# A change to a kernel

A Trainium2 kernel in Tile. Each change is traced through the code before it is run; then its result is given, and at the end why.

## The inputs

From the reference program:

~~~python
D_MODEL = 1024
BATCH = 1
SEQ = 2048
DEPTH = 1
D_MIX = D_MODEL
HEAD_DIM = 64
RWKV_WIDTH = D_MIX // 2
SB_WIDTH = D_MIX - RWKV_WIDTH
RWKV_HEADS = RWKV_WIDTH // HEAD_DIM
SB_HEADS = SB_WIDTH // HEAD_DIM
DECAY_LORA = 64
ICLR_LORA = 64
SHIFT_COLS = 3 * RWKV_WIDTH + DECAY_LORA + ICLR_LORA
RWKV_COLS = SHIFT_COLS + RWKV_WIDTH
SB_COLS = 4 * SB_WIDTH
IN_COLS = RWKV_COLS + SB_COLS
Q_BLOCK = 128
NORM_EPS = 1e-6
GN_EPS = 64e-5
kernel_name = "hymba_rwkv7_stickbreaking_adaln"
_drawn_inputs = setup_inputs
def setup_inputs(seed: int = 0) -> dict:
    key = jax.random.key(seed)
    ks = jax.random.split(key, 20)
    nrm = lambda k, shape, s: s * jax.random.normal(k, shape, jnp.float32)
    return {
        "x": nrm(ks[0], (BATCH, SEQ, D_MODEL), 1.0),
        "c": nrm(ks[1], (BATCH, D_MODEL), 1.0),
        "norm_g": 1.0 + nrm(ks[2], (DEPTH, D_MODEL), 0.05),
        "ada_w": nrm(ks[3], (DEPTH, D_MODEL, 3 * D_MODEL), 0.5 * D_MODEL ** -0.5),
        "ada_b": nrm(ks[4], (DEPTH, 3 * D_MODEL), 0.02),
        "w_in": nrm(ks[5], (DEPTH, D_MODEL, IN_COLS), D_MODEL ** -0.5),
        "w_out": nrm(ks[6], (DEPTH, D_MIX, D_MODEL), D_MIX ** -0.5),
        "tshift_mu": jax.random.uniform(ks[7], (DEPTH, SHIFT_COLS), jnp.float32),
        "decay_w0": jax.random.uniform(ks[8], (DEPTH, RWKV_WIDTH), jnp.float32, minval=-4.0, maxval=1.0),
        "decay_w2": nrm(ks[9], (DEPTH, DECAY_LORA, RWKV_WIDTH), 0.5 * DECAY_LORA ** -0.5),
        "iclr_a0": nrm(ks[10], (DEPTH, RWKV_WIDTH), 0.5),
        "iclr_a2": nrm(ks[11], (DEPTH, ICLR_LORA, RWKV_WIDTH), 0.5 * ICLR_LORA ** -0.5),
        "k_k": 0.85 + nrm(ks[12], (DEPTH, RWKV_WIDTH), 0.05),
        "k_a": 1.0 + nrm(ks[13], (DEPTH, RWKV_WIDTH), 0.05),
        "r_k": nrm(ks[14], (DEPTH, RWKV_HEADS, HEAD_DIM), 0.1),
        "rwkv_ln_w": 1.0 + nrm(ks[15], (DEPTH, RWKV_WIDTH), 0.05),
        "rwkv_ln_b": nrm(ks[16], (DEPTH, RWKV_WIDTH), 0.02),
        "sb_norm_g": 1.0 + nrm(ks[17], (DEPTH, SB_WIDTH), 0.05),
        "final_g": 1.0 + nrm(ks[18], (D_MODEL,), 0.05),
    }
def setup_inputs(seed=0):
    import zlib
    import numpy as np
    out = dict(_drawn_inputs(seed))
    spreads = {}
    factors = {'norm_g': 2.99,
     'ada_b': 3.179,
     'decay_w2': 5.08,
     'k_k': 64.0,
     'k_a': 5.847,
     'rwkv_ln_w': 33.825,
     'rwkv_ln_b': 64.0,
     'sb_norm_g': 34.506}
    for name, (base, spread) in spreads.items():
        noise = np.random.default_rng([zlib.crc32(name.encode()), seed]).standard_normal(out[name].shape)
        drawn = base * np.exp(spread * noise) if base else spread * noise
        out[name] = __import__('jax').numpy.asarray(drawn.astype(out[name].dtype))
    for name, factor in factors.items():
        out[name] = (out[name] * factor).astype(out[name].dtype)
    return out
~~~

## The kernel

This version passes the check below. Parts that the changes do not touch are left out, as marked.

~~~python
import math
from contextlib import ExitStack, contextmanager, nullcontext
import concourse.bass as bass
from concourse import mybir
from concourse.masks import make_identity
F32 = mybir.dt.float32
F32R = mybir.dt.float32r
F16 = mybir.dt.float16
BF16 = mybir.dt.bfloat16
I32 = mybir.dt.int32
AF = mybir.ActivationFunctionType
ALU = mybir.AluOpType
AX = mybir.AxisListType
PSUM = bass.MemoryType.PSUM
DRAM = bass.MemoryType.DRAM
P = 128
D = 1024
KB = D // P
TB = 512
NEG_E = -math.exp(-0.5)
def _bc(ap, shape):
    return ap.to_broadcast(shape)
def _side(*jobs):
    jobs = [[g, 0.0, float(t)] for g, t in jobs]
    while jobs:
        j = min(jobs, key=lambda x: x[1] / x[2])
        try:
            c = next(j[0])
        except StopIteration:
            jobs.remove(j)
            continue
        j[1] += c
        yield c
def _prio(tc, gen, off):
    while True:
        with tc.high_priority(off):
            try:
                c = next(gen)
            except StopIteration:
                return
        yield c
def _merge(*jobs):
    _run(_side(*jobs))
def _run(gen):
    for _ in gen:
        pass
class _Slots:
    def __init__(self, nc, base, words, used, bufs):
        self.nc, self.base, self.words, self.used, self.bufs = nc, base, words, used, bufs
        self.rings, self.made = {}, {}
    def tile(self, shape, dtype, name, tag=None, bufs=None):
        tag = tag or name
        n = self.bufs if bufs is None else bufs
        ring = self.rings.setdefault(tag, [[], 0])
        size = math.prod(shape[1:]) * (2 if dtype in (F16, BF16) else 4)
        if len(ring[0]) < n:
            ring[0].append(self.used[0])
            self.used[0] += -(-size // 32) * 32
            assert self.used[0] <= 4 * self.words
        o = ring[0][ring[1] % n]
        ring[1] += 1
        key = (o, str(dtype), tuple(shape))
        if key not in self.made:
            self.made[key] = self.nc.alloc_sbuf_tensor_at(f"kept_{name}{o}", shape, dtype, offset=self.base + o)
        t = self.made[key]
        return t[tuple(slice(None) for _ in shape)]
def trunk(nc, a, out):
    import concourse.tile as tile
    ctx = ExitStack()
    PE, V, A, G, DMA = nc.tensor, nc.vector, nc.scalar, nc.gpsimd, nc.sync
    S = a["x"].shape[1]
    NB = S // TB
# ... lines 73 to 75 left out
    words = 23848
    ctx.enter_context(nc.sbuf_tensor("kept", [P, words], F32))
    used = [0]
    cp, hp, wp = (_Slots(nc, base, words, used, n) for n in (1, max(NB, 4), 5))
    def dram(name, shape):
        return nc.dram_tensor(name, shape, F32, kind="Internal").ap()
    stage = ExitStack()
    tc = stage.enter_context(tile.TileContext(nc, schedule_with_timeline_sim=True, name="attention"))
    sm = stage.enter_context(tc.tile_pool(name="small", bufs=2))
    pp = stage.enter_context(tc.tile_pool(name="ps", bufs=2, space=PSUM))
    NM = [2, 2, 2]
    def mm_ps(name="mm"):
        return pp.tile([P, TB], F32, tag="mm", bufs=NM[0], name=name)
    def z_ps(name="z"):
        return pp.tile([P, TB], F32, tag="z", bufs=NM[1], name=name)
    def tr_ps(name="tr"):
        return pp.tile([P, TB], F32, tag="tr", bufs=NM[2], name=name)
    def av_ps(name="av"):
        return pp.tile([P, TB], F32, tag="av", bufs=1, name=name)
    ident = cp.tile([P, P], F32, name="ident")
    make_identity(nc, ident)
    ones = cp.tile([P, P], F32, name="ones")
    G.memset(ones, 1.0)
    mhalf = cp.tile([P, 8], F32, name="mhalf")
    G.memset(mhalf, -0.5)
    id2 = cp.tile([P, 64], F32, name="id2")
    V.tensor_copy(out=id2[0:64], in_=ident[0:64, 0:64])
    V.tensor_copy(out=id2[64:128], in_=ident[64:128, 64:128])
    crow = cp.tile([8, P], F32, name="crow")
    DMA.dma_start(out=crow, in_=a["c"][0].rearrange("(r c) -> r c", c=P))
    vecs = [("ng", a["norm_g"], 0, 8), ("bsc", a["ada_b"], D, 8),
            ("bsh", a["ada_b"], 0, 8), ("mu", a["tshift_mu"], 0, 13), ("w0", a["decay_w0"], 0, 4),
# ... lines 108 to 111 left out
    cps = tr_ps("cps")
    PE.transpose(cps[:, 0:8], crow, ident[0:8, 0:8])
    cact = cp.tile([P, 8], F32, name="cact")
    A.activation(out=cact, in_=cps[:, 0:8], func=AF.Sigmoid)
    V.tensor_tensor(out=cact, in0=cact, in1=cps[:, 0:8], op=ALU.mult)
    rows = cp.tile([P, P], F32, name="rows")
    col = {}
    r0 = 0
    for i, (nm, ap, off, n) in enumerate(vecs):
        src = ap.rearrange("o h n -> o (h n)") if len(ap.shape) == 3 else ap
        A.dma_start(out=rows[r0:r0 + n], in_=src[0, off:off + n * P].rearrange("(r c) -> r c", c=P))
        col[nm] = r0
        r0 += n
    pv_ps = tr_ps()
    PE.transpose(pv_ps[:, 0:nrow], rows[0:nrow], ident[0:nrow, 0:nrow])
    pv = cp.tile([P, nrow], F32, name="pv")
    V.tensor_copy(out=pv, in_=pv_ps[:, 0:nrow])
    def vec(nm, n=1, o=0):
        return pv[:, col[nm] + o:col[nm] + o + n]
    w0h = cp.tile([P, 4], F32, name="w0h")
    V.tensor_scalar(out=w0h, in0=vec("w0", 4), scalar1=0.5, scalar2=None, op0=ALU.mult)
    a0h = cp.tile([P, 4], F32, name="a0h")
    V.tensor_scalar(out=a0h, in0=vec("a0", 4), scalar1=0.5, scalar2=None, op0=ALU.mult)
    kah = cp.tile([P, 4], F32, name="kah")
    V.tensor_scalar(out=kah, in0=vec("ka", 4), scalar1=0.5, scalar2=None, op0=ALU.mult)
    kam = cp.tile([P, 4], F32, name="kam")
    V.tensor_scalar(out=kam, in0=vec("ka", 4), scalar1=-0.5, scalar2=1.0, op0=ALU.mult, op1=ALU.add)
    nkk = cp.tile([P, 4], F32, name="nkk")
    V.tensor_scalar(out=nkk, in0=vec("kk", 4), scalar1=-1.0, scalar2=None, op0=ALU.mult)
    mu1 = cp.tile([P, 13], F32, name="mu1")
# ... lines 142 to 144 left out
    def load_x(b):
        xs = []
        for i in range(4):
            xt = xp_.tile([P, D], F32, tag="xa", name="xt")
            DMA.dma_start(out=xt, in_=x2[b * TB + i * P:b * TB + (i + 1) * P])
            xs.append(xt)
        xblk[b] = xs
    sbk = stage.enter_context(ExitStack())
    kp = sbk.enter_context(tc.tile_pool(name="kv", bufs=1))
    xctx = ExitStack()
    xp_ = xctx.enter_context(tc.tile_pool(name="xp", bufs=10))
    def ada_rows(e, k):
        ad = xp_.tile([P, D], F32, tag="xa", name="ad")
        DMA.dma_start(out=ad, in_=ada_w[k * P:(k + 1) * P, e * D:(e + 1) * D])
        return ad
    macc = [None, None]
    def mod_row(e, k):
        ad = ada_rows(e, k)
        if k == 0:
            V.tensor_scalar(out=macc[e], in0=ad, scalar1=cact[:, 0:1], scalar2=None, op0=ALU.mult)
        else:
            V.scalar_tensor_tensor(out=macc[e], in0=ad, scalar=cact[:, k:k + 1], in1=macc[e],
                                   op0=ALU.mult, op1=ALU.add)
    mod = tr_ps("mod")
    for e in range(2):
        mrow = [f("mrow") for f in ((z_ps, z_ps) if e == 0 else (mm_ps, mm_ps))]
        for k in range(KB):
            ad = ada_rows(e, k)
            for i in range(2):
                PE.matmul(mrow[i][0:1], cact[:, k:k + 1], ad[:, i * TB:(i + 1) * TB], start=k == 0, stop=k == KB - 1)
        if e == 0:
            load_x(0)
        modr = xp_.tile([P, D], F32, tag="macc", bufs=2, name="modr")
        for i in range(2):
            A.activation(out=modr[0:1, i * TB:(i + 1) * TB], in_=mrow[i][0:1], func=AF.Copy)
        for m in range(8):
            PE.matmul(mod[:, 8 * e + m:8 * e + m + 1], modr[0:1, m * P:(m + 1) * P], ones[0:1, 0:1],
                      start=True, stop=True)
    shift = cp.tile([P, 8], F32, name="shift")
    V.tensor_tensor(out=shift, in0=mod[:, 0:8], in1=vec("bsh", 8), op=ALU.add)
    gk = cp.tile([P, 8], F32, name="gk")
    V.tensor_tensor(out=gk, in0=mod[:, 8:16], in1=vec("bsc", 8), op=ALU.add)
    V.scalar_tensor_tensor(out=gk, in0=gk, scalar=1.0, in1=vec("ng", 8), op0=ALU.add, op1=ALU.mult)
    bnd = cp.tile([P, 8], F32, name="bnd")
    ash = cp.tile([P, 8], F32, name="ash")
# ... lines 190 to 193 left out
    hsc = cp.tile([P, 8], F32, name="hsc")
    V.tensor_scalar(out=hsc.bitcast(I32), in0=bnd.bitcast(I32), scalar1=0x7F800000, scalar2=None,
                    op0=ALU.bitwise_and)
    his = cp.tile([P, 8], F32, name="his")
    V.tensor_scalar(out=his, in0=hsc, scalar1=2.0 ** -14, scalar2=None, op0=ALU.mult)
    V.reciprocal(out=hsc, in_=his)
    gs = cp.tile([P, 8], F32, name="gs")
    V.tensor_tensor(out=gs, in0=gk, in1=hsc, op=ALU.mult)
    shs = cp.tile([P, 8], F32, name="shs")
    V.tensor_tensor(out=shs, in0=shift, in1=hsc, op=ALU.mult)
    hm = cp.tile([P, 2, 64], F32, name="hm")
# ... lines 205 to 207 left out
    hm2 = cp.tile([P, 2], F32, name="hm2")
    V.tensor_copy(out=hm2, in_=hm[:, :, 0])
    xmask = cp.tile([P, 1, 2, 64], F32, name="xmask")
    fmask = cp.tile([P, 1, 64], F32, name="fmask")
    pidx = xp_.tile([P, 64], I32, tag="pidx", bufs=1, name="pidx")
    cidx = xp_.tile([P, 64], I32, tag="cidx", bufs=1, name="cidx")
# ... lines 214 to 221 left out
    def make_h(b):
        xs = xblk[b]
        for xt in xs:
            st6 = sm.tile([P, 2, 6], F32, name="xst6")
            mv = sm.tile([P, 2], F32, name="xmv")
# ... lines 227 to 229 left out
            ss = sm.tile([P, 1], F32, name="ss")
# ... lines 231 to 233 left out
            rs = sm.tile([P, 1], F32, name="rs")
# ... lines 235 to 239 left out
        hh = hp.tile([P, KB, TB], F16, tag="hth", name="hh")
        hl = hp.tile([P, KB, TB], F16, tag="htl", name="hl")
        for k in range(KB):
            tp = tr_ps()
            for i in range(4):
                PE.transpose(tp[:, i * P:(i + 1) * P], xs[i][:, k * P:(k + 1) * P], ident)
            h32 = xp_.tile([P, TB], F32, tag="h32", bufs=3, name="h32")
            A.activation(out=h32, in_=tp, func=AF.Identity, scale=gs[:, k:k + 1], bias=shs[:, k:k + 1])
            A.activation(out=hh[:, k], in_=h32, func=AF.Copy)
            V.tensor_tensor(out=hl[:, k], in0=h32, in1=hh[:, k], op=ALU.subtract)
# ... lines 250 to 252 left out
    W = {}
    SB0 = 2176
    WCOL = {"q": (SB0, None), "k": (SB0 + 512, None), "v": (SB0 + 1024, None), "g": (SB0 + 1536, None),
            "r": (1664, None), "z": (1536, 12), "rr": (0, 0), "rk": (512, 4), "rv": (1024, 8)}
    def w_load(kind, j, early=False):
        c0 = WCOL[kind][0] + j * P
        if early:
            raw = xp_.tile([P, D], F32, tag="xa", name="raw").rearrange("p (k c) -> p k c", k=KB)
        else:
            raw = wp.tile([P, KB, P], F32, tag="raw", bufs=1, name="raw")
        DMA.dma_start(out=raw, in_=w_in[:, c0:c0 + P].rearrange("(k p) c -> p k c", p=P))
        wm = sm.tile([P, KB], F32, name="wm")
        V.tensor_reduce(out=wm, in_=raw, axis=AX.X, op=ALU.max, apply_absolute_value=True)
        V.tensor_tensor(out=wm, in0=wm, in1=his, op=ALU.mult)
        m1 = sm.tile([P, 1], F32, name="m1")
        V.tensor_reduce(out=m1, in_=wm, axis=AX.X, op=ALU.max)
        W[kind, j] = (raw, m1)
    def w_split(kind, j):
        raw, m1 = W[kind, j]
        wh = wp.tile([P, KB, P], F16, tag="wh", name="wh")
        wl = wp.tile([P, KB, P], F16, tag="wl", name="wl")
        dg = wl.rearrange("p k c -> p (k c)")[:, 0:2 * P].bitcast(F32)
        A.activation(out=dg, in_=ident, func=AF.Copy, scale=m1)
        yield 0.3
        tp = tr_ps("wtp")
        PE.matmul(tp[:, 0:P], ones, dg, start=True, stop=True)
        yield 0.2
        mx = sm.tile([P, 1], F32, name="mx")
        V.tensor_reduce(out=mx, in_=tp[:, 0:P], axis=AX.X, op=ALU.max)
        V.tensor_scalar(out=mx, in0=mx, scalar1=1e-30, scalar2=None, op0=ALU.max)
        p2 = sm.tile([P, 1], F32, name="p2")
        V.tensor_scalar(out=p2.bitcast(I32), in0=mx.bitcast(I32), scalar1=0x7F800000, scalar2=None,
                        op0=ALU.bitwise_and)
        uns = wp.tile([P, 1], F32, tag="uns", bufs=8, name="uns")
        V.tensor_scalar(out=uns, in0=p2, scalar1=2.0 ** -14, scalar2=None, op0=ALU.mult)
        ws = sm.tile([P, 1], F32, name="ws")
        V.reciprocal(out=ws, in_=uns)
        rk = sm.tile([P, KB, 1], F32, name="rkw")
        V.tensor_scalar(out=rk[:, :, 0], in0=his, scalar1=ws, scalar2=None, op0=ALU.mult)
        (V if kind == "k" and j == 0 else G).tensor_tensor(out=raw, in0=raw, in1=_bc(rk, [P, KB, P]), op=ALU.mult)
        A.activation(out=wh, in_=raw, func=AF.Copy)
        V.tensor_tensor(out=wl, in0=raw, in1=wh, op=ALU.subtract)
        W[kind, j] = (wh, wl, uns)
        m = WCOL[kind][1]
        if m is not None:
            um = wp.tile([P, 1], F32, tag="um", bufs=8, name="um")
            u1 = wp.tile([P, 1], F32, tag="u1", bufs=8, name="u1")
            V.tensor_tensor(out=um, in0=uns, in1=vec("mu", 1, m + j), op=ALU.mult)
            V.tensor_tensor(out=u1, in0=uns, in1=mu1[:, m + j:m + j + 1], op=ALU.mult)
            W[kind, j] += (um, u1)
    def w_prep(kind, j):
        w_load(kind, j, True)
        _run(w_split(kind, j))
    order = []
    def pin(ins):
        order.append(ins.ins)
    def pinned():
        for p, i in zip(order, order[1:]):
            tc.add_manual_dep(i, p.name, mybir.DependencyInfo(mybir.DependencyClass.NoSync,
                                                              mybir.DependencyReason.DATA), reason="order")
        order.clear()
    def inproj(w, b, name):
        wh, wl = w[0], w[1]
        ps = mm_ps(name)
        for k in range(KB):
            pin(PE.matmul(ps, wh[:, k], hth[b][:, k], start=k == 0, stop=False))
            pin(PE.matmul(ps, wh[:, k], htl[b][:, k], start=False, stop=False))
            pin(PE.matmul(ps, wl[:, k], hth[b][:, k], start=False, stop=k == KB - 1))
            yield 0.65
        return ps
    def inproj_tok(w, b, name):
        wh, wl = w[0], w[1]
        ps = mm_ps(name)
        for i in range(4):
            t = slice(i * P, (i + 1) * P)
            for k in range(KB):
                pin(PE.matmul(ps[:, t], hth[b][:, k, t], wh[:, k], start=k == 0, stop=False))
                pin(PE.matmul(ps[:, t], hth[b][:, k, t], wl[:, k], start=False, stop=False))
                pin(PE.matmul(ps[:, t], htl[b][:, k, t], wh[:, k], start=False, stop=k == KB - 1))
                if k % 4 == 3:
                    yield 0.65
        return ps
    ydram = [[dram(f"y{m}_{b}", [P, TB]) for b in range(NB)] for m in range(8)]
    zero1 = cp.tile([P, 1], F32, name="zero1")
    G.memset(zero1, 0.0)
    def shifted(pool, w, b, mrow, carry, dst, tag="t2", bufs=2):
        ps = yield from inproj(w, b, "pss")
        t2 = pool.tile([P, TB + 1], F32, tag=tag, bufs=bufs, name="t2")
        um, u1 = w[3], w[4]
        A.activation(out=t2[:, 1:TB + 1], in_=ps, func=AF.Copy, scale=um)
        V.tensor_copy(out=t2[:, 0:1], in_=carry)
        nxt = sm.tile([P, 1], F32, tag=f"carry{mrow}", bufs=2, name="nxt")
        V.tensor_copy(out=nxt, in_=t2[:, TB:TB + 1])
        V.scalar_tensor_tensor(out=dst, in0=ps, scalar=u1, in1=t2[:, 0:TB], op0=ALU.mult, op1=ALU.add)
        return nxt
# ... lines 348 to 350 left out
    NST = 4 * NB
    kst, vst, qst = {}, {}, {}
    def proj_q(n):
        j, b = divmod(n, NB)
        wq = W["q", j]
        qt = kp.tile([P, 2, 2, TB], F32R, tag="qt", bufs=2, name="qt")
        ps = yield from inproj(wq, b, "psq")
        A.activation(out=qt[:, 0, 0], in_=ps, func=AF.Copy, scale=wq[2])
        V.scalar_tensor_tensor(out=qt[:, 0, 1], in0=ps, scalar=wq[2], in1=qt[:, 0, 0].bitcast(F32),
                               op0=ALU.mult, op1=ALU.subtract)
        DMA.dma_start(out=qt[64:128, 1].bitcast(F32), in_=qt[64:128, 0].bitcast(F32))
        DMA.dma_start(out=qt[0:64, 1].bitcast(F32), in_=qt[64:128, 0].bitcast(F32))
        DMA.dma_start(out=qt[64:128, 0].bitcast(F32), in_=qt[0:64, 0].bitcast(F32))
        qst[n] = qt
    def proj_k(n):
        j, b = divmod(n, NB)
        wk = W["k", j]
        kt = kp.tile([P, 2, TB], F32R, tag="kt", bufs=NB + 1, name="kt")
        ps = yield from inproj(wk, b, "psk")
        lo = kp.tile([P, TB], F32R, tag="klo", bufs=1, name="klo")
        A.activation(out=kt[:, 0], in_=ps, func=AF.Copy, scale=wk[2])
        V.scalar_tensor_tensor(out=lo, in0=ps, scalar=wk[2], in1=kt[:, 0].bitcast(F32),
                               op0=ALU.mult, op1=ALU.subtract)
        DMA.dma_start(out=kt[64:128, 1].bitcast(F32), in_=kt[64:128, 0].bitcast(F32))
        DMA.dma_start(out=kt[0:64, 1].bitcast(F32), in_=lo[64:128].bitcast(F32))
        DMA.dma_start(out=kt[64:128, 0].bitcast(F32), in_=lo[0:64].bitcast(F32))
        kst[n] = kt
    def proj_v(n):
        j, b = divmod(n, NB)
        wv = W["v", j]
        vt = kp.tile([P, 4, 2, 2, 64], F32R, tag="vt", bufs=NB + 1, name="vt")
        ps = (yield from inproj_tok(wv, b, "psv")).rearrange("p (t h d) -> p t h d", t=4, h=2)
        A.activation(out=vt[:, :, :, 0, :], in_=ps, func=AF.Copy, scale=wv[2])
        V.scalar_tensor_tensor(out=vt[:, :, :, 1, :], in0=ps, scalar=wv[2],
                               in1=vt[:, :, :, 0, :].bitcast(F32), op0=ALU.mult, op1=ALU.subtract)
        vst[n] = vt
    def proj_g(kind, j, b, pool):
        wg = W[kind, j]
        ps = yield from inproj(wg, b, "psg")
        sg = pool.tile([P, TB], F32, tag="sg", bufs=2, name="sg")
        A.activation(out=sg, in_=ps, func=AF.Sigmoid, scale=wg[2])
        V.scalar_tensor_tensor(out=sg, in0=ps, scalar=wg[2], in1=sg, op0=ALU.mult, op1=ALU.mult)
        DMA.dma_start(out=ydram[j if kind == "r" else 4 + j][b], in_=sg)
    first = []
    def combine(j, b, pool):
        if pool is None:
            both = wp.tile([P, 2, TB], F32, tag="raw", bufs=1, name="both")
            ol, sg = both[:, 0].rearrange("p (q c) -> p q c", q=4), both[:, 1]
        else:
            ol = pool.tile([P, 4, P], F32, tag="ol", bufs=1, name="ol")
            sg = pool.tile([P, TB], F32, tag="sgl", bufs=1, name="sgl")
        DMA.dma_start(out=ol, in_=bass.AP(tensor=odram.tensor, offset=odram.offset + b * TB * TB + j * P,
                                          ap=[[TB, P], [P * TB, 4], [1, P]]))
        DMA.dma_start(out=sg, in_=ydram[4 + j][b])
        for _ in range(1 if pool is None else 3):
            yield 0.8
        tp = tr_ps()
        with tc.issue_after(first[0]) if first else nullcontext():
            for q in range(4):
                PE.transpose(tp[:, q * P:(q + 1) * P], ol[:, q], ident)
        yield 0.45
        V.scalar_tensor_tensor(out=sg, in0=tp, scalar=vec("sbg", 1, j), in1=sg, op0=ALU.mult, op1=ALU.mult)
        DMA.dma_start(out=ydram[4 + j][b], in_=sg)
    NS, NU, LEAD, LAG = 11, 6, 7, 1
# ... lines 415 to 417 left out
    held = []
    def step(n):
        if n not in steps:
            b = n % NB
            steps[n] = ([(h, kb) for h in range(2) for kb in range(b, -1, -1)], {}, {}, {})
        return steps[n]
    def scores(n, i, sb):
        j, b = divmod(n, NB)
        groups, att, carry, _ = step(n)
        qt = qst[n]
# ... lines 428 to 430 left out
        diag = kb == b
        nk = (q + 1) * P if diag else TB
        qs = slice(q * P, (q + 1) * P)
        z = z_ps()
        pin(PE.matmul(z[:, 0:nk], qt[:, h, 0, qs], kt[:, h, 0:nk], start=True, stop=False))
        pin(PE.matmul(z[:, 0:nk], qt[:, h, 1, qs], kt[:, h, 0:nk], start=False, stop=True))
        u = sb.tile([P, TB + 1], F32, tag="u", bufs=NU, name="u")
        s = sb.tile([P, TB], F32, tag="s", bufs=NS, name="s")
# ... lines 439 to 442 left out
        if diag:
# ... lines 444 to 446 left out
            V.tensor_tensor_scan(out=ur, data0=ur, data1=mr, initial=u[:, nk:nk + 1], op0=ALU.mult, op1=ALU.max)
        else:
            G.tensor_copy(out=u[:, nk:nk + 1], in_=carry[h, q][:, 0:1])
            V.tensor_tensor_scan(out=ur, data0=ur, data1=mr, initial=u[:, nk:nk + 1], op0=ALU.mult, op1=ALU.bypass)
# ... lines 451 to 454 left out
    def turn(n, i, sb):
# ... lines 456 to 459 left out
        tp = tr_ps()
# ... lines 461 to 463 left out
        ah = sb.tile([P, TB], F32R, tag="ah", bufs=LAG + 1, name="ah")
        al = sb.tile([P, TB], F32R, tag="al", bufs=LAG + 1, name="al")
# ... lines 466 to 468 left out
    def weigh(sb, n, i, ah, al, r):
# ... lines 470 to 480 left out
        if last:
            if h == 0:
                avs["o"] = sb.tile([P, TB], F32, tag="o2", bufs=1, name="o2")
            hs = slice(64 * h, 64 * h + 64)
            lo = sb.tile([P, TB], F32, tag="ot", bufs=1, name="olo")
# ... lines 486 to 489 left out
    def finish(n, o2, sb):
        j, b = divmod(n, NB)
        tp = tr_ps("otp")
        for q in range(4):
            PE.transpose(tp[:, q * P:(q + 1) * P], o2[:, q * P:(q + 1) * P], ident)
        o8 = sb.tile([P, 8, 64], F32, tag="o2", bufs=1, name="otok")
        A.activation(out=o8.rearrange("p a d -> p (a d)"), in_=tp, func=AF.Copy)
        on = sb.tile([P, TB], F32, tag="ot", bufs=1, name="on").rearrange("p (t d) -> p t d", t=8)
        G.tensor_tensor(out=on, in0=o8, in1=o8, op=ALU.mult)
        ssq = sm.tile([P, 8, 1], F32, name="ssq")
        V.tensor_reduce(out=ssq[:, :, 0], in_=on, axis=AX.X, op=ALU.add)
        V.tensor_scalar(out=ssq, in0=ssq, scalar1=1.0 / 64, scalar2=1e-6, op0=ALU.mult, op1=ALU.add)
        rsq = sm.tile([P, 8, 1], F32, name="rsq")
        G.tensor_tensor(out=rsq[:, :, 0], in0=ssq[:, :, 0], in1=mhalf, op=ALU.pow)
        G.tensor_tensor(out=on, in0=o8, in1=_bc(rsq, [P, 8, 64]), op=ALU.mult)
        DMA.dma_start(out=bass.AP(tensor=odram.tensor, offset=odram.offset + 4 * b * TB + j * P,
                                  ap=[[4 * NB * TB, P], [TB, 4], [1, P]]),
                      in_=on.rearrange("p (t h) d -> p t (h d)", h=2))
    def attend(n, sb):
        p0 = seq.index((n, 0))
        p1 = p0 + 8 * (n % NB + 1)
# ... lines 511 to 526 left out
    def gate_row():
        macc.append(xp_.tile([P, D], F32, tag="macc", bufs=2, name="macc"))
        gr = xp_.tile([P, D], F32, tag="macc", bufs=2, name="gr")
        DMA.dma_start(out=gr[0:1], in_=a["ada_b"][:, 2 * D:3 * D])
        for k in range(KB):
            mod_row(2, k)
        for e in range(2):
            gps = mm_ps("gps")
            PE.matmul(gps[0:1], ones[:, 0:1], macc[2][:, e * TB:(e + 1) * TB], start=True, stop=True)
            V.tensor_tensor(out=gr[0:1, e * TB:(e + 1) * TB], in0=gps[0:1], in1=gr[0:1, e * TB:(e + 1) * TB],
                            op=ALU.add)
        DMA.dma_start(out=gdram.rearrange("(o k) c -> o (k c)", o=1), in_=gr[0:1])
    def proj_qkv(n):
        yield from proj_k(n)
        yield from proj_v(n)
        yield from proj_q(n)
    def make_hs(*bs):
        for b in bs:
            yield from make_h(b)
            if b + 2 < NB:
                load_x(b + 2)
    for kind in "kvq":
        w_prep(kind, 0)
    load_x(1)
    _run(make_hs(0))
    _merge((make_hs(1), 3.6), (proj_qkv(0), 15.6))
    w_load("g", 0, True)
    _merge((make_hs(*range(2, NB)), 3.6 * (NB - 2)), (proj_qkv(1), 15.6), (w_split("g", 0), 0.3))
    gate_row()
    order.clear()
    xctx.close()
    cz = [zero1]
    def proj_z(b, pool):
        z2 = pool.tile([P, TB], F32, tag="sg", bufs=2, name="z2")
        cz[0] = yield from shifted(pool, W["z", 0], b, "z", cz[0], z2, "u", NU)
        DMA.dma_start(out=lzd[b], in_=z2)
    def fill(n, sb):
        j, b = divmod(n, NB)
        end = j == NB - 1
        def g(kind, gb):
            return proj_g(kind, j, gb, sb)
        def kqv(m):
            yield from proj_k(m)
            yield from proj_q(m)
            yield from proj_v(m)
        if b == 0:
            if j > 0:
                yield from w_split("g", j)
            w_load("r", j)
            yield from kqv(n + 1 if j > 0 else 2)
        if b == 1:
            yield from kqv(n + 1 if j > 0 else 3)
            yield from g("g", 2 if j > 0 else 3)
        if b == 2:
            yield from w_split("r", j)
            w_load("z" if end else "k", 0 if end else j + 1)
            if j > 0:
                yield from kqv(n + 1)
            yield from g("g", 3 if j > 0 else 2)
            yield from g("r", 3)
            yield from g("r", 2)
        if b == 3 and not end:
            yield from w_split("k", j + 1)
            w_load("q", j + 1)
            yield from g("g", 1)
            yield from w_split("q", j + 1)
            w_load("v", j + 1)
            yield from proj_k(n + 1)
            yield from w_split("v", j + 1)
            w_load("g", j + 1)
            yield from proj_q(n + 1)
            yield from proj_v(n + 1)
            yield from g("g", 0)
            yield from g("r", 0)
            yield from g("r", 1)
        if b == 3 and end:
            yield from w_split("z", 0)
            w_load("rk", 0)
            yield from g("g", 1)
            yield from proj_z(0, sb)
            yield from proj_z(1, sb)
            yield from g("r", 1)
            yield from w_split("rk", 0)
            w_load("rr", 0)
            yield from g("g", 0)
            yield from g("r", 0)
            yield from w_split("rr", 0)
            w_load("rv", 0)
            yield from proj_z(2, sb)
            yield from w_split("rv", 0)
            yield from proj_z(3, sb)
        if j > 0:
            yield from combine(j - 1, b, sb)
    def fill_work(n):
        j, b = divmod(n, NB)
        if n == NST - 1:
            return 5.2 * 8 + 4.6
        return 5.2 * ((3, 4, 6, 7)[b] - 3 * (n == 2)) + 2.85 * (j > 0) + (0.5, 0, 0.5, 1.4)[b]
    dts = []
    with tc.tile_pool(name="sb", bufs=2) as sb:
        dmask = pp.tile([P, TB], F32, tag="dmask", bufs=1, name="dmask")
        dm = sb.tile([P, TB], F32, tag="ot", bufs=1, name="dm")
# ... lines 629 to 632 left out
        for n in range(NST):
            b = n % NB
            _merge((attend(n, sb), 8.6 + 10.48 * b), (fill(n, sb), fill_work(n)))
            if n == 1:
                zeros = sb.tile([P, TB], F32, tag="ot", bufs=1, name="zeros")
# ... lines 638 to 644 left out
    pinned()
    sbk.close()
    HS = [slice(0, 64), slice(64, 128)]
    stage.close()
    stage = ExitStack()
    tc = stage.enter_context(tile.TileContext(nc, name="rwkv"))
    sm = stage.enter_context(tc.tile_pool(name="small", bufs=2))
    dp = stage.enter_context(tc.tile_pool(name="dram", bufs=1, space=DRAM))
    pp = stage.enter_context(tc.tile_pool(name="ps", bufs=2, space=PSUM))
    NM[:] = [3, 2, 2]
    rwk = stage.enter_context(ExitStack())
    rc = rwk.enter_context(tc.tile_pool(name="rwc", bufs=1, reuse_waits="tile"))
    rst = rc.tile([P, TB], F32, name="rst")
# ... lines 658 to 660 left out
    w2 = rc.tile([P, P], F32, name="w2")
    for m in range(2):
        DMA.dma_start(out=w2[HS[m]], in_=w2d[m][:, 0:P])
    w2h = rc.tile([P, 2, TB], F32R, name="w2h")
    w2l = rc.tile([P, TB], F32R, name="w2l")
    lzs = [dp.tile([2, P, TB], F32, name=f"lzs{b}") for b in range(NB)]
    def split_w2():
        for m in range(2):
            raw = rp_.tile([P, TB], F32, tag="kn", name="w2r")
            for h in range(2):
                DMA.dma_start(out=raw[HS[h]], in_=w2d[m])
            G.tensor_copy(out=w2h[:, m], in_=raw)
            G.tensor_tensor(out=w2l[HS[m]], in0=raw[HS[m]], in1=w2h[HS[m], m].bitcast(F32), op=ALU.subtract)
    def split_lz(b, lz):
        hi = rp_.tile([P, TB], F32, tag="kn", name="lzh").bitcast(F32R)
        lo = rp_.tile([P, TB], F32, tag="tmp", name="lzl").bitcast(F32R)
        A.activation(out=hi, in_=lz, func=AF.Copy)
        G.tensor_tensor(out=lo, in0=lz, in1=hi.bitcast(F32), op=ALU.subtract)
        for m, t in ((0, hi), (1, lo)):
            DMA.dma_start(out=lzs[b][0, HS[m]], in_=t[0:64].bitcast(F32))
            DMA.dma_start(out=lzs[b][1, HS[1 - m]], in_=t[64:128].bitcast(F32))
    rw = rwk.enter_context(tc.tile_pool(name="rw", bufs=1, reuse_waits="tile"))
    rpk = ExitStack()
    rp_ = rpk.enter_context(tc.tile_pool(name="rp", bufs=1, reuse_waits="tile"))
    ep = rp_.tile([P, 8, 65], F32, name="ep")
    G.memset(ep[:, :, 0:1], 1.0)
    pr = rp_.tile([64, 2 * 256 + 80], F32, name="pr")
    G.memset(pr, 0.0)
    G.memset(pr[:, 256:512:17], 1.0)
    pb = rp_.tile([64, 256 + 80], F32, name="pb")
    G.memset(pb, 0.0)
    def view(t, o, *dims):
        return bass.AP(tensor=t.tensor, offset=t.offset + o, ap=[list(t.ap[0])] + [list(d) for d in dims])
    def invert():
        pt = rp_.tile([64, 512], F32, tag="pt", name="pt")
        yb = rp_.tile([64, 64], F32, tag="yb", name="yb")
        o = 256
        def mult(out, a, c):
            V.tensor_tensor(out=out, in0=a, in1=c, op=ALU.mult)
        def addup(out, a):
            V.tensor_reduce(out=out, in_=a, axis=AX.X, op=ALU.add)
# ... lines 702 to 726 left out
    def burst():
        traced = tc.nc.cur_bb.bb.instructions
        last = traced[-1]
        with tc.high_priority(400):
            yield
        start = next(k for k in reversed(range(len(traced))) if traced[k] is last) + 1
        mms = behind + [i for i in traced[start:] if i.engine == first[0].engine]
        behind[:] = mms[-1:]
        for p, i in zip(mms, mms[1:]):
            tc.add_manual_dep(i, p.name, mybir.DependencyInfo(mybir.DependencyClass.NoSync,
                                                              mybir.DependencyReason.DATA), reason="burst")
    mtt = rw.tile([P, 8, P], F32, name="mtt")
    G.memset(mtt, 0.0)
    s0 = rc.tile([P, 64], F32, name="s0")
    G.memset(s0, 0.0)
    def cv8(ap):
        return ap.rearrange("p (c t) -> p c t", t=64)
    blk, car = {}, {}
    def rw_start(j):
        bork = rp_.tile([P, P], F32, tag="bork", bufs=2, name="bork")
        V.tensor_scalar(out=bork, in0=hm.rearrange("p h d -> p (h d)"), scalar1=vec("rk", 1, j),
                        scalar2=None, op0=ALU.mult)
        car[j] = [zero1, zero1, zero1, bork]
    def stage_p(n):
        j, b = divmod(n, NB)
        B = blk[n] = {}
        X = V if n == 0 else G
# ... lines 754 to 756 left out
        if j == 0:
            lz = rp_.tile([P, TB], F32, tag="th", name="lz")
            A.dma_start(out=lz, in_=lzd[b])
        else:
            lz = [rp_.tile([P, TB], F32R, tag=t, name="lz" + t) for t in ("lw", "th")]
            for m in range(2):
                DMA.dma_start(out=lz[m].bitcast(F32), in_=lzs[b][m])
        rt = rp_.tile([P, TB], F32, tag="rt", name="rt")
        kt = rp_.tile([P, TB], F32, tag="kt", name="kt")
        vt = B["vt"] = rw.tile([P, TB], F32, tag="vt", bufs=2, name="vt")
        ar = B["ar"] = rw.tile([P, 2, 8, 64], F32, tag="ar", bufs=2, name="ar")
        bk = B["bk"] = rw.tile([P, 8, 2, 64], F32, tag="bk", name="bk")
        dc = B["dc"] = sm.tile([P, 8, 1], F32, tag="dc", bufs=4, name="dc")
        def shift_in(i, w, name, dst):
            cr[i] = yield from shifted(rp_, w, b, name, cr[i], dst)
# ... lines 772 to 777 left out
        def lora(m, name):
            ps = mm_ps(name)
            if j == 0:
                ins = PE.matmul(ps, w2[HS[m]], lz[HS[m]], start=True, stop=True)
            else:
                ins = PE.matmul(ps, w2h[:, m, js], lz[m], start=True, stop=False)
            return ps, ins.ins
        def rates():
# ... lines 786 to 793 left out
            lw = rate["lw"] = rp_.tile([P, TB], F32, tag="lw", name="lw")
            A.activation(out=lw, in_=pw, func=AF.Tanh, scale=0.5, bias=w0h[:, j:j + 1])
            th = rate["th"] = rp_.tile([P, TB], F32, tag="th", name="th")
# ... lines 797 to 802 left out
        def keys():
            lw, th = rate["lw"], rate["th"]
            kn = rp_.tile([P, TB], F32, tag="kn", name="kn")
            A.activation(out=kn, in_=kt, func=AF.Copy, scale=nkk[:, j:j + 1])
            sq = rp_.tile([P, TB], F32, tag="tmp", name="sq")
            A.activation(out=sq, in_=kn, func=AF.Square)
            ks = rp_.tile([P, TB + 1], F32, tag="t2", bufs=2, name="ks")[:, 0:TB]
# ... lines 810 to 815 left out
            nt = rp_.tile([P, 8, 1], F32, name="nt")
            V.tensor_scalar(out=nt[:, :, 0], in0=pn[:, 0:8], scalar1=1e-24, scalar2=-2.0, op0=ALU.max, op1=ALU.mult)
            V.reciprocal(out=nt, in_=nt)
            nr = rp_.tile([P, TB], F32, tag="tmp", name="nr")
# ... lines 820 to 839 left out
        PE.matmul(pbo, cr[3], rt, start=True, stop=True)
        yield 0.85
        xv = rw.tile([P, TB], F32, tag="xv", name="xv")
        V.tensor_tensor(out=xv, in0=pbo, in1=vt, op=ALU.mult)
        B["xv"] = dp.tile([P, TB], F32, tag="xvd", bufs=4, name="xvd")
        DMA.dma_start(out=B["xv"], in_=xv)
    def stage_x(n):
        B = blk[n]
        ar, bk, dt = B["ar"], B["bk"], dts[n % 2]
        mt = B["mt"] = rw.tile([P, 2, 4, 2, 2, 64], F32, tag="mt", bufs=2, name="mt")
        mn = B["mn"] = []
        for g in range(2):
            mn.append(rw.tile([P, 2, 2, 2, 64], F32, tag="mn", bufs=4, name="mn"))
# ... lines 853 to 866 left out
        dn = dp.tile([2, 8, 65, 64], F32, tag="dn", bufs=2, name="dn")
# ... lines 868 to 877 left out
        t16 = B["t16"] = rw.tile([P, 2, 8, 64], F32, tag="t16", name="t16")
# ... lines 879 to 881 left out
    IH = [(i, h) for i in range(4) for h in range(2)]
    def stage_t(n):
        B = blk[n]
# ... lines 885 to 894 left out
        zg = B["zg"] = rw.tile([P, 2, 4, 2, 64], F32, tag="zg", name="zg")
# ... lines 896 to 901 left out
        ab = B["ab"] = rw.tile([P, 4, 2, 2, 64], F32, tag="ab", name="ab")
# ... lines 903 to 916 left out
    def stage_l(n):
        B = blk[n]
        mn, t16 = B["mn"], B["t16"]
        rf = B["rf"] = rw.tile([P, 8, 64], F32, tag="rf", name="rf")
# ... lines 921 to 927 left out
        ft = rw.tile([P, 8, 64], F32, tag="ft", name="ft")
# ... lines 929 to 946 left out
    def stage_z(n):
        B = blk[n]
        ar, rf, ab, zg, mt, dc = (B[k] for k in ("ar", "rf", "ab", "zg", "mt", "dc"))
        at = rw.tile([P, 4, 2, 64], F32, tag="at", name="at")
# ... lines 951 to 964 left out
        rq = B["rq"] = rw.tile([P, 8, 64], F32, tag="rq", name="rq")
# ... lines 966 to 989 left out
        n0 = B["n0"] = rw.tile([P, 8, 64], F32, tag="n0", name="n0")
        V.tensor_tensor(out=n0, in0=np_, in1=_bc(dc, [P, 8, 64]), op=ALU.mult)
        y0 = B["y0"] = rw.tile([P, 4, 2, 64], F32, tag="y0", name="y0")
# ... lines 993 to 995 left out
    def stage_c(n):
        b = n % NB
        B = blk[n]
        rq, n0, y0, dc = (B[k] for k in ("rq", "n0", "y0", "dc"))
        sall = rw.tile([P, 8, 64], F32, tag="sall", bufs=2, name="sall")
        before = [s0 if b == 0 else state[0]] + [sall[:, ch] for ch in range(7)]
# ... lines 1002 to 1017 left out
        ysb = B["ysb"] = rw.tile([P, 4, 2, 64], F32, tag="ysb", name="ysb")
# ... lines 1019 to 1021 left out
    def stage_g(n):
        j, b = divmod(n, NB)
        B = blk.pop(n)
        ysb = B["ysb"]
        xv = rw.tile([P, TB], F32, tag="xv", name="xvr")
        DMA.dma_start(out=xv, in_=B["xv"])
        gv = rw.tile([P, TB], F32, tag="gv", name="gv")
        DMA.dma_start(out=gv, in_=ydram[j][b])
        st6 = sm.tile([P, 8, 6], F32, name="st6")
        mv = sm.tile([P, 8, 2], F32, name="mv")
# ... lines 1032 to 1034 left out
        vr = sm.tile([P, 8, 1], F32, name="vr")
# ... lines 1036 to 1041 left out
        tp = z_ps("ytp")
# ... lines 1043 to 1048 left out
    def stage_pw(n):
        j, b = divmod(n, NB)
        if b == 0:
            rw_start(j)
        yield from stage_p(n)
        if j < 3:
            if b > 0:
                yield from w_split(("rk", "rr", "rv")[b - 1], j + 1)
            if b < 3:
                w_load(("rk", "rr", "rv")[b], j + 1)
    def stage_gtl(n):
        gn = stage_g(n - 1) if n > 0 else iter(())
        yield 1.0
        yield next(gn, 0)
        if n + 1 < NST:
            yield from stage_t(n + 1)
        yield from gn
        if n + 1 < NST:
            yield from stage_l(n + 1)
            while n >= 0 and n not in chained:
                yield 0.3
            yield from stage_z(n + 1)
    def combines():
        for b in range(NB):
            yield from combine(3, b, None)
# ... lines 1074 to 1076 left out
    def load_wout(k2):
        wh = hp.tile([P, 2, D], F32R, tag="hth", name="woh")
        wl = hp.tile([P, 2, D], F32R, tag="htl", name="wol")
        for e in range(2):
            k = 2 * k2 + e
            raw = wp.tile([P, D], F32, tag="raw", bufs=1, name="wor")
# ... lines 1083 to 1090 left out
    def load_y(b, e):
        yt = []
        for m2 in range(4):
            if (b, e) == (0, 0):
                t = wp.tile([P, 2, 2 * P], F32, tag="wh" if m2 < 2 else "wl", name="yt")
            else:
                t = op.tile([P, 2, 2 * P], F32, tag="yt", bufs=4, name="yt")
            for m in range(2):
                DMA.dma_start(out=t[:, m], in_=ydram[2 * m2 + m][b][:, 2 * e * P:2 * (e + 1) * P])
            yt.append(t)
        ys[b, e] = yt
    def split_y(b, i):
        hi, lo = [], []
        yt = ys[b, i // 2]
        for m4 in range(2):
            h = wp.tile([P, 4, P], F32R, tag="wh", name="yh")
            l = wp.tile([P, 4, P], F32R, tag="wl", name="yl")
# ... lines 1108 to 1115 left out
    def out_proj(b):
# ... lines 1117 to 1120 left out
        for i in range(4):
            yh, yl = nxt
            ro = slice(b * TB + i * P, b * TB + (i + 1) * P)
            xt = op.tile([P, D], F32, tag="xr", bufs=2, name="xr")
            DMA.dma_start(out=xt, in_=x2[ro])
            for n in range(2):
# ... lines 1127 to 1137 left out
                yg = op.tile([P, TB], F32, tag="yg", bufs=1, name="yg")
                V.tensor_tensor(out=yg, in0=ps, in1=gate[:, ns], op=ALU.mult)
                G.tensor_tensor(out=xt[:, ns], in0=xt[:, ns], in1=yg, op=ALU.add)
            junk = wp.tile([P, D], F32, tag="raw", bufs=1, name="junk")
            ss = sm.tile([P, 1], F32, name="ssf")
            A.activation(out=junk, in_=xt, func=AF.Square, accum_out=ss)
            V.tensor_scalar(out=ss, in0=ss, scalar1=1.0 / D, scalar2=1e-6, op0=ALU.mult, op1=ALU.add)
            rs = sm.tile([P, 1], F32, name="rsf")
# ... lines 1146 to 1148 left out
    for n in range(NST):
# ... lines 1150 to 1159 left out
        if n + 3 == NST:
            load_y(0, 0)
            rpk.close()
            op = rwk.enter_context(tc.tile_pool(name="op", bufs=1, reuse_waits="tile"))
            gate = op.tile([P, D], F32, name="gate")
            A.dma_start(out=gate, in_=gdram.rearrange("(o k) c -> o (k c)", o=1).to_broadcast([P, D]))
            fg = op.tile([P, D], F32, name="fg")
# ... lines 1167 to 1171 left out
_INS = ["x", "c", "norm_g", "ada_w", "ada_b", "w_in", "w_out", "tshift_mu", "decay_w0", "decay_w2",
        "iclr_a0", "iclr_a2", "k_k", "k_a", "r_k", "rwkv_ln_w", "rwkv_ln_b", "sb_norm_g", "final_g"]
def kernel(**inputs):
# ... lines 1175 to 1179 left out
    for name in _INS:
        arr = np.ascontiguousarray(inputs[name])
        arrays[f"in_{name}"] = arr
        aps[name] = nc.dram_tensor(f"in_{name}", arr.shape, mybir.dt.from_np(arr.dtype), kind="ExternalInput").ap()
    o = nc.dram_tensor("out_0", inputs["x"].shape, F32, kind="ExternalOutput").ap()
# ... lines 1185 to 1188 left out
~~~

## The check

Each version is built for the chip and then run in the instruction-level simulator with its race detector on. The run must end, and the outputs must be finite and agree with the reference within bounds. A version can fail by a data race, a semaphore race, a deadlock, NaN or inf, wrong values, a read of memory that it has not written, or a refusal by the build. The simulator fills memory that was never written with NaN and refuses most reads of bytes that still belong to an earlier tile. Tile gives a tile its slot at its first write; tiles of one tag take their slots in the order in which the code first writes them, while other ready work may be reordered; a deadlock over slots is found when the kernel is built. The race detector takes semaphore waits and drains, with what follows from them, as order. Queue order serves between TensorE's matmuls and transposes, except in the row-tile case below; on another engine it does not order a compute instruction's write after an earlier compute instruction's read, whatever the distance. It also counts as data races, when nothing orders them, two engines on one PSUM bank and 32-partition quadrant, reads included; two matmuls from different row tiles of one tiling mode into one bank and quadrant; and two Pool instructions in which different Q7 cores both read or both write the same 16 partitions, the cores being counted from each operand's start partition. A wait on an engine's compute instruction covers its earlier compute instructions. Most reads of SBUF or PSUM bytes last written under another tensor's name are refused, padding included.

## Change 1, to the kernel above

~~~diff
--- before.py
+++ after.py
@@ -83,8 +83,11 @@
     tc = stage.enter_context(tile.TileContext(nc, schedule_with_timeline_sim=True, name="attention"))
     sm = stage.enter_context(tc.tile_pool(name="small", bufs=2))
     pp = stage.enter_context(tc.tile_pool(name="ps", bufs=2, space=PSUM))
-    NM = [2, 2, 2]
+    NM = [1, 3, 2]
+    early = [True]
     def mm_ps(name="mm"):
+        if early[0]:
+            return z_ps(name)
         return pp.tile([P, TB], F32, tag="mm", bufs=NM[0], name=name)
     def z_ps(name="z"):
         return pp.tile([P, TB], F32, tag="z", bufs=NM[1], name=name)
@@ -167,7 +170,7 @@
                                    op0=ALU.mult, op1=ALU.add)
     mod = tr_ps("mod")
     for e in range(2):
-        mrow = [f("mrow") for f in ((z_ps, z_ps) if e == 0 else (mm_ps, mm_ps))]
+        mrow = [f("mrow") for f in ((z_ps, z_ps) if e == 0 else (z_ps, av_ps))]
         for k in range(KB):
             ad = ada_rows(e, k)
             for i in range(2):
@@ -273,9 +276,10 @@
         wl = wp.tile([P, KB, P], F16, tag="wl", name="wl")
         dg = wl.rearrange("p k c -> p (k c)")[:, 0:2 * P].bitcast(F32)
         A.activation(out=dg, in_=ident, func=AF.Copy, scale=m1)
-        yield 0.3
+        yield 0.6
+        yield 0.6
         tp = tr_ps("wtp")
-        PE.matmul(tp[:, 0:P], ones, dg, start=True, stop=True)
+        pin(PE.matmul(tp[:, 0:P], ones, dg, start=True, stop=True))
         yield 0.2
         mx = sm.tile([P, 1], F32, name="mx")
         V.tensor_reduce(out=mx, in_=tp[:, 0:P], axis=AX.X, op=ALU.max)
@@ -411,7 +415,7 @@
         yield 0.45
         V.scalar_tensor_tensor(out=sg, in0=tp, scalar=vec("sbg", 1, j), in1=sg, op0=ALU.mult, op1=ALU.mult)
         DMA.dma_start(out=ydram[4 + j][b], in_=sg)
-    NS, NU, LEAD, LAG = 11, 6, 7, 1
+    NS, NU, LEAD, LAG = 10, 5, 6, 2
     seq, steps = [], {}
     for n in range(NST):
         seq += [(n, i) for i in range(8 * (n % NB + 1))]
@@ -563,12 +567,15 @@
     def fill(n, sb):
         j, b = divmod(n, NB)
         end = j == NB - 1
+        def paused(gen):
+            yield from gen
+            yield 0.8
         def g(kind, gb):
-            return proj_g(kind, j, gb, sb)
+            return paused(proj_g(kind, j, gb, sb))
         def kqv(m):
-            yield from proj_k(m)
-            yield from proj_q(m)
-            yield from proj_v(m)
+            yield from paused(proj_k(m))
+            yield from paused(proj_q(m))
+            yield from paused(proj_v(m))
         if b == 0:
             if j > 0:
                 yield from w_split("g", j)
@@ -591,11 +598,11 @@
             yield from g("g", 1)
             yield from w_split("q", j + 1)
             w_load("v", j + 1)
-            yield from proj_k(n + 1)
+            yield from paused(proj_k(n + 1))
             yield from w_split("v", j + 1)
             w_load("g", j + 1)
-            yield from proj_q(n + 1)
-            yield from proj_v(n + 1)
+            yield from paused(proj_q(n + 1))
+            yield from paused(proj_v(n + 1))
             yield from g("g", 0)
             yield from g("r", 0)
             yield from g("r", 1)
@@ -603,8 +610,8 @@
             yield from w_split("z", 0)
             w_load("rk", 0)
             yield from g("g", 1)
-            yield from proj_z(0, sb)
-            yield from proj_z(1, sb)
+            yield from paused(proj_z(0, sb))
+            yield from paused(proj_z(1, sb))
             yield from g("r", 1)
             yield from w_split("rk", 0)
             w_load("rr", 0)
@@ -612,17 +619,18 @@
             yield from g("r", 0)
             yield from w_split("rr", 0)
             w_load("rv", 0)
-            yield from proj_z(2, sb)
+            yield from paused(proj_z(2, sb))
             yield from w_split("rv", 0)
-            yield from proj_z(3, sb)
+            yield from paused(proj_z(3, sb))
         if j > 0:
             yield from combine(j - 1, b, sb)
     def fill_work(n):
         j, b = divmod(n, NB)
         if n == NST - 1:
-            return 5.2 * 8 + 4.6
-        return 5.2 * ((3, 4, 6, 7)[b] - 3 * (n == 2)) + 2.85 * (j > 0) + (0.5, 0, 0.5, 1.4)[b]
+            return 6.0 * 8 + 5.6
+        return 6.0 * ((3, 4, 6, 7)[b] - 3 * (n == 2)) + 2.85 * (j > 0) + (1.5, 0, 1.5, 4.4)[b]
     dts = []
+    early[0] = False
     with tc.tile_pool(name="sb", bufs=2) as sb:
         dmask = pp.tile([P, TB], F32, tag="dmask", bufs=1, name="dmask")
         dm = sb.tile([P, TB], F32, tag="ot", bufs=1, name="dm")
~~~

### Trace

1. Hunks in order.
   - `NM = [1, 3, 2]`, `early`: PSUM tags mm 2→1 and z 2→3. While `early[0]` holds, `mm_ps` hands out z tiles.
   - `mrow` for e=1 takes one z tile and the av bank.
   - `w_split`: `yield 0.3` becomes two of 0.6, and the wtp matmul is pinned.
   - `NS, NU, LEAD, LAG = 10, 5, 6, 2`: tags s, u, ah, al and the look-ahead of `scores`.
   - `paused`: a 0.8 yield after each projection in `fill`.
   - `fill_work`: 5.2 becomes 6.0 per projection, with larger split terms.
   - `early[0] = False` before the sb pool opens.

2. PSUM count. Before: mm 2 + z 2 + tr 2 + av 1 + dmask 1 = 8 banks. After: 1 + 3 + 2 + 1 + 1 = 8. The second context sets `NM[:] = [3, 2, 2]`, which with av is 8, with `early[0]` already False. The banks fit.

3. Early phase. For e=0 the two `mrow` tiles take z slots 0 and 1, read by `A.activation(out=modr...)`. For e=1 a third z slot and av are used, and their readers follow in the same iteration. `mod` holds one tr slot until `gk`; `make_h` and wtp are traced after that. `inproj` and `gate_row` then draw on three z slots, and each tile's readers are traced before the third tile after it. `order.clear()` after `gate_row()` discards the early pins. This closes.

4. SBUF of the sb pool. s loses 2048 bytes. u loses 513·4 = 2052, padded to 2080. ah and al gain 2048 each. The net is 4096 − 4128 = −32 bytes per partition, so there is no space problem.

5. NU = 5. Steps run four q per (h, kb) group, so `G.tensor_copy(out=u[:, nk:nk + 1], in_=carry[h, q][:, 0:1])` at step i reads what step i−4 left. If the carry is a slice of u, tiles i−4 through i are live: five, equal to NU. `proj_z` also takes a u slot, but all the readers of `t2` are traced beside its write. The line that sets the carry is left out, but the count holds in the worst printed reading. LAG = 2 with `bufs=LAG + 1` gives ah and al three slots for turns i−2 to i, which is consistent.

6. The pinned wtp matmul. Its input `dg` comes from ScalarE out of `ident` and `m1`, both traced earlier. Its tr slot is one of two; `turn` or `finish` can hold the other. The reader of wtp is a VectorE reduce that needs no later matmul. The pin follows trace order, so it makes no cycle by itself.

7. mm = 1. Question: can a pinned matmul that needs the only mm slot stand ahead of a matmul which must run before that slot is freed? In `proj_q`, `ps` is freed only after `A.activation(out=qt[:, 0, 0], in_=ps...)` and the following VectorE op. That activation is the first write of a `qt` tile, `bufs=2`. The next `inproj_tok` starts with `ps = mm_ps(name)` and a pinned matmul.

8. The qt slots by trip. Before attention, `proj_qkv(0)` and `proj_qkv(1)` fill both.
   - `fill(0)` runs `kqv(2)`, and qt(2) needs qt(0) released, so all `scores(0, ·)`.
   - `fill(1)` runs `kqv(3)`, and qt(3) needs qt(1) released, so all 16 `scores(1, ·)`, because qt(2) is still waiting to be used.
   - From n=4 on, `kqv(n + 1)` needs only qt(n−1), whose scores are already traced.

9. Trip n=0. `fill_work` = 18 + 1.5 = 19.5. proj_k costs 5.2 + 0.8 and proj_q the same, so the first matmul of proj_v is traced at 12.0/19.5 = 0.615. `attend(0)` has 8 steps, so about five are done. With a look-ahead of 6, all scores(0) are traced by step 2. The cycle does not form here.

10. Trip n=1. `fill_work` = 6.0·4 = 24. The qt(3) activation is traced at 11.2, then the pause brings the count to 12.0, and proj_v's first matmul is traced when fill resumes at 12.0/24 = 0.5. `_side` lets attend run until its share passes 0.5 of 8.6 + 10.48 = 19.08, that is 9.54. The 16 steps are two equal heads of eight, so this is step 8, perhaps partly traced. With LEAD = 6 the scores reach step 13 or 14 at that point; step 15 belongs to attend step 9, share about 0.58. The body of `attend` is partly left out, so the exact split of yields is not visible.

11. What follows. The order list then reads, in part: psq matmuls, psv first matmul, scores(1,15). `pinned()` turns each neighbouring pair into an edge.
    - psv's first matmul needs the mm slot, held by psq.
    - psq is freed by the qt(3) activation, which needs a qt slot, held by qt(1) and qt(2).
    - qt(1) is released after scores(1,15), whose matmuls are pinned behind psv's first matmul.

    That is a closed cycle over slots and PE order. No other engine can break it, since qt(2) also needs later scores.

12. Check against the constants of the old version. With mm = 2, psv took the second slot. The next mm tile, psg, came at 15.6/20.8 = 0.75, or step 12, and a look-ahead of 7 had passed step 15 by then. So the old numbers left room, and the new ones remove it through mm = 1 and LEAD = 6. The 0.8 pause moves proj_v's first matmul against the qt write but leaves it at half of the total.

13. The remaining places. The kt and vt rings have NB+1 = 5 slots. kt(5) in `fill(4)` needs scores(3) finished, which is traced. vt(5) is written late in `fill(4)`, after any weigh deferred by LAG = 2. In `fill(3)`, qt(4) needs qt(2), whose scores are done. No further fault appears.

14. Weighing. Space, carries and pins close. The cycle of step 11 follows if the yields in the unprinted part of `attend` are spread evenly. It would be met at build, before any value is computed. The forecast is a deadlock over the single mm slot and the two qt slots in the n=1 trip.

Verdict before the run: it deadlocks (chance of passing: 36 in 100).

### Result

The version deadlocked.

~~~text
DeadlockException: Deadlock detected!
Tile qt_1768 (needed by I-1858, InstActivation from kernel.py::362) is waiting for a slot of tag 'qt' (without tag= or offset=, a tile's tag is its name) of pool 'kv' (bufs=2); all of that tag's slots are held by qt_1088, qt_1350.
Tile psv_1875 (needed by I-1876, InstMatmult from kernel.py::333) is waiting for a slot of tag 'mm' of pool 'ps' (bufs=1); all of that tag's slots are held by psq_1769.
If the tiles on a line above must be live at the same time, raise bufs= for their tag or give some of them another tag.
  line 1193, in kernel: trunk(nc, aps, o)
  line 656, in trunk: stage.close()
~~~

## Trying a fix

Step 11 found this cycle. Its psq is psq_1769, holder of the one mm slot; psv's first matmul is I-1876; the qt(3) activation is I-1858 on qt_1768; qt(1) and qt(2) are qt_1350 and qt_1088 in some order.

~~~diff
--- before.py
+++ after.py
@@ -583,6 +583,12 @@
             yield from kqv(n + 1 if j > 0 else 2)
         if b == 1:
-            yield from kqv(n + 1 if j > 0 else 3)
+            if j > 0:
+                yield from kqv(n + 1)
+            else:
+                yield from paused(proj_k(3))
+                yield from paused(proj_v(3))
             yield from g("g", 2 if j > 0 else 3)
+            if j == 0:
+                yield from paused(proj_q(3))
         if b == 2:
             yield from w_split("r", j)
~~~

In trip 1, proj_q(3) now comes last, so no later projection waits for psq in that trip; the next mm tile belongs to trip 2, after every scores(1, i) is traced. The qt(3) tile is first needed for scores(3, 0), late in trip 2. Slot counts, space and fill_work stay as they are. The remaining risk is a second fault behind this one, such as the tr slots with the pinned wtp, or NS, NU and LAG in unprinted lines. Chance of passing: 77 in 100.

The patched version passed the check.

The run confirms that moving `proj_q(3)` behind `g("g", 3)` cures the fault; the patched version was not run on a chip. `NM`, `LEAD` and the pauses stay; given up is tracing qt(3) ahead of psv and psg in trip 1. `fill(0)` keeps the old k, q, v order: it passed, but still relies on the scores being traced before psv's first matmul, so it is the other place to reorder.

## Why change 1 failed

The rule is the message's: a tile waits until a slot of its tag is free. The code supplies the other half, since `pinned()` keeps the pinned matmuls in trace order. In the version before the change, the second `mm` slot let psv go ahead while psq still waited for its `qt` slot, so the remaining scores could follow on TensorE.

On a chip. The build stops while the instructions are being ordered, so no program exists and nothing reaches a chip.

The trace in hindsight. Step 11 decided it, on the counts of steps 8 and 10.

Step 5's count also holds with the `t2` of `proj_z` in it. If the carry is a slice of u, a `t2` between u tiles i−4 and i takes the fifth slot beside u(i−4) to u(i−1). Its printed readers need no later u tile, so its slot comes free for u(i). The line that sets the carry is left out, but the patched version keeps `NU` at 5 and passed, so five slots suffice for the check.

Steps 9 to 12 and 14 rested on an even spread of yields in the partly printed `attend`. The first run settles that the cycle closes, but not the exact step. The passing run bears out step 13's finding of no further fault, for the patched version.

To carry over. When a PSUM tag loses slots under a pinned matmul order, check each evacuation that is the first write of a ringed SBUF tile. Every pinned matmul that must run before the ring's slot comes free has to be traced before the pinned matmul that needs that PSUM slot again.
